# A change to a kernel

A Trainium2 kernel in Tile. Each change is traced through the code before it is run; then its result is given, and at the end why.

## The inputs

From the reference program:

~~~python
D_MODEL = 2048
BATCH = 1
SEQ = 512
DEPTH = 1
D_MIX = D_MODEL
D_LRU = D_MIX // 2
D_RWKV = D_MIX - D_LRU
LRU_HEADS = 4
LRU_HEAD_DIM = D_LRU // LRU_HEADS
CONV_WIDTH = 4
LRU_C = 8.0
RWKV_HEAD_DIM = 64
RWKV_HEADS = D_RWKV // RWKV_HEAD_DIM
W_LORA = 64
A_LORA = 64
G_LORA = 160
RWKV_PROJ_W = 3 * D_RWKV + W_LORA + A_LORA + G_LORA
IN_W = 2 * D_LRU + RWKV_PROJ_W
D_FF = -(-8 * D_MODEL // (3 * 256)) * 256
N_MOD = 6
RMS_EPS = 1e-6
GN_EPS = 64e-5
L2_EPS = 1e-12
kernel_name = "hybrid_rglru_rwkv7_adaln_layer"
_IN_SPLITS = [D_LRU, 2 * D_LRU]
_RWKV_SPLITS = [int(s) for s in np.cumsum([D_RWKV, D_RWKV, D_RWKV, W_LORA, A_LORA])]
_first_inputs = setup_inputs
~~~

The reference program's inputs, by name, type and shape:

~~~text
x: float32 [1, 512, 2048]
c: float32 [1, 2048]
w_ada: float32 [1, 2048, 12288]
b_ada: float32 [1, 12288]
norm_mix_g: float32 [1, 2048]
w_in: float32 [1, 2048, 5408]
conv_w: float32 [1, 4, 1024]
conv_b: float32 [1, 1024]
lru_wa: float32 [1, 4, 256, 256]
lru_ba: float32 [1, 1024]
lru_wx: float32 [1, 4, 256, 256]
lru_bx: float32 [1, 1024]
lru_lambda: float32 [1, 1024]
rwkv_mu: float32 [1, 3360]
rwkv_w0: float32 [1, 1024]
rwkv_w2: float32 [1, 64, 1024]
rwkv_a0: float32 [1, 1024]
rwkv_a2: float32 [1, 64, 1024]
rwkv_g2: float32 [1, 160, 1024]
rwkv_k_k: float32 [1, 1024]
rwkv_k_a: float32 [1, 1024]
rwkv_r_k: float32 [1, 16, 64]
rwkv_ln_g: float32 [1, 1024]
rwkv_ln_b: float32 [1, 1024]
w_out: float32 [1, 2048, 2048]
norm_ffn_g: float32 [1, 2048]
w_gu: float32 [1, 2048, 11264]
w_down: float32 [1, 5632, 2048]
final_norm_g: float32 [2048]
~~~

## The kernel

This version passes the check below. Parts that the changes do not touch are left out, as marked.

~~~python
from contextlib import ExitStack
import numpy as np
import concourse.bass as bass
import concourse.tile as tile
from concourse import mybir
F32 = mybir.dt.float32
BF16 = mybir.dt.bfloat16
F32R = mybir.dt.float32r
AF = mybir.ActivationFunctionType
ALU = mybir.AluOpType
AX = mybir.AxisListType
PSUM = bass.MemoryType.PSUM
DRAM = bass.MemoryType.DRAM
P = 128
S = 512
D = 2048
KT = D // P
D_LRU = 1024
D_FF = 5632
FT = D_FF // P
NPAIR = 8
NCH = 8
C = 64
# ... lines 24 to 55 left out
def _constants():
# ... lines 57 to 66 left out
    con[:, _COFF["xinit"]:][:, :P] = (
        np.arange(32)[None, :, None] == 8 * np.arange(4)[None, None, :] + r).reshape(P, P)
# ... lines 69 to 72 left out
class Layer:
    def __init__(self, ctx, tc, ins, out):
        self.ctx, self.tc, self.nc, self.i, self.out = ctx, tc, tc.nc, ins, out
    def vec(self, name, j=0):
        o = _VOFF[name] + j
        return self.vecs[:, o:o + 1]
# ... lines 79 to 81 left out
    def ps(self, tag):
        return self.psum.tile([P, S], F32, tag=tag, name=f"ps_{tag}", bufs=self.psb[tag])
    def split_into(self, hi, lo, src):
        nc = self.nc
        nc.scalar.copy(out=hi, in_=src)
        nc.vector.tensor_tensor(out=lo, in0=src, in1=hi.bitcast(F32), op=ALU.subtract)
    def open_weights(self, ctx, name, cols, raw, split):
        self.wp = ctx.enter_context(self.tc.tile_pool(name=name, bufs=2))
        self.wc, self.wb = cols, (raw, split)
    def load_split(self, src, n):
        raw = self.wp.tile([P, self.wc], F32, tag="raw", name="wraw", bufs=self.wb[0])
        self.nc.sync.dma_start(out=raw[:, :n], in_=src)
        hi = self.wp.tile([P, self.wc], F32R, tag="whi", name="whi", bufs=self.wb[1])
        lo = self.wp.tile([P, self.wc], F32R, tag="wlo", name="wlo", bufs=self.wb[1])
        with self.tc.high_priority():
            self.split_into(hi[:, :n], lo[:, :n], raw[:, :n])
        return hi, lo
    def mm3(self, ps, w, x, start, stop):
        mm = self.nc.tensor.matmul
        mm(ps, lhsT=w[0], rhs=x[0], start=start, stop=False)
        mm(ps, lhsT=w[0], rhs=x[1], start=False, stop=False)
        self.pe = mm(ps, lhsT=w[1], rhs=x[0], start=False, stop=stop).ins
    def gemm_steps(self, ps, src, acts):
        nk = len(acts)
        kp = self.wc // P
        for k0 in range(0, nk, kp):
            kn = min(kp, nk - k0)
            hi, lo = self.load_split(src[:, k0 * P:(k0 + kn) * P], kn * P)
            for k in range(kn):
                sl = slice(k * P, (k + 1) * P)
                self.mm3(ps, (hi[:, sl], lo[:, sl]), acts[k0 + k], k0 + k == 0, k0 + k == nk - 1)
                yield
    def gemm(self, *args):
        for _ in self.gemm_steps(*args):
            pass
    def weave(self, streams, filler):
        t = 0.0
        live = [[g, 0.0, None] for g in streams]
        fcond = None
        while live:
            for st in live:
                if st[1] <= t and (st[2] is None or st[2]()):
                    try:
                        with self.tc.issue_after(self.pe):
                            dur, lat, st[2] = next(st[0])
                        t += dur
                        st[1] = t + lat
                    except StopIteration:
                        live.remove(st)
                    break
            else:
                if filler is not None and (fcond is None or fcond()):
                    try:
                        fcond = next(filler)
                        t += 0.65
                    except StopIteration:
                        filler = None
                else:
                    t = min(st[1] for st in live if st[2] is None or st[2]())
    def mod_pair(self, j):
# ... lines 142 to 149 left out
        nc.vector.tensor_tensor(out=self.mod[:, j:j + 17:16], in0=part, in1=self.vecs[:, o:o + 17:16],
                                op=ALU.add)
    def mod_steps(self, js, pool, tags):
        nc = self.nc
        n = len(js)
        part = self.small.tile([P, n, 4], F32, tag="adaparts", name="adaparts", bufs=1)
        for h in range(4):
            sl = slice(h * S, (h + 1) * S)
            cb = pool.tile([P, S], F32, tag=tags[0], name="cbq", bufs=tags[1])
            nc.sync.dma_start(out=cb, in_=self.csilu[:, sl].to_broadcast([P, S]))
            for m, j in enumerate(js):
                t = pool.tile([P, S], F32, tag=tags[2], name="adaq", bufs=tags[3])
                nc.sync.dma_start(out=t, in_=self.i["w_ada"][j, :, sl])
                nc.vector.scalar_tensor_tensor(out=t, in0=t, scalar=1.0, in1=cb, op0=ALU.mult,
                                               op1=ALU.mult, accum_out=part[:, m, h:h + 1])
                yield
        dst = self.mod[:, js[0]:js[0] + n]
        nc.vector.tensor_reduce(out=dst, in_=part, op=ALU.add, axis=AX.X)
        o = _VOFF["b_ada"] + js[0]
        nc.vector.tensor_tensor(out=dst, in0=dst, in1=self.vecs[:, o:o + n], op=ALU.add)
    def mod_cols(self, *args):
        for _ in self.mod_steps(*args):
            pass
    def mod_scale(self, col, sc, g):
        self.nc.vector.scalar_tensor_tensor(
            out=col, in0=self.mod[:, sc:sc + 1], scalar=1.0, in1=g, op0=ALU.add, op1=ALU.mult)
    def square(self, acc, x, k, pool):
        if k == 0:
            self.nc.scalar.activation(out=acc, in_=x, func=AF.Square)
        else:
            t = pool.tile([P, S], F32, tag="ft", name="sqt", bufs=2)
            self.nc.scalar.activation(out=t, in_=x, func=AF.Square)
            self.nc.vector.tensor_tensor(out=acc, in0=acc, in1=t, op=ALU.add)
    def norm(self, acc, tag):
        nc = self.nc
        ps = self.ps(tag)
        for j in range(4):
            nc.tensor.matmul(ps[:, j:j + 1], lhsT=acc[:, j * P:(j + 1) * P], rhs=self.ones[:, 0:1],
                             start=True, stop=True)
        t = self.small.tile([P, 4], F32, tag="rstd", name="rstd", bufs=1)
        nc.scalar.activation(out=t, in_=ps[:, 0:4], func=AF.Sqrt, scale=1.0 / D, bias=self.eps[:, 0:1])
        nc.vector.reciprocal(out=t, in_=t)
        ps = self.ps(tag)
        for j in range(4):
            sl = slice(j * P, (j + 1) * P)
            nc.vector.tensor_scalar(out=acc[:, sl], in0=self.con("ident"), scalar1=t[:, j:j + 1],
# ... lines 196 to 220 stand in the diff
        self.y = [None] * 16
        self.ydram = [self.dram.tile([P, S], F32, name=f"y{j}") for j in range(16)]
        self.cons = self.const.tile([P, NCON], F32, name="cons")
        self.vecs = self.const.tile([P, NVEC], F32, name="vecs")
        self.mod = self.const.tile([P, 96], F32, name="mod")
        self.cols = self.const.tile([P, 32], F32, name="cols")
        self.eps = self.const.tile([P, 2], F32, name="eps")
        self.ones = self.const.tile([P, P], F32, name="ones")
        nc.gpsimd.memset(self.ones, 1.0)
        nc.gpsimd.memset(self.eps[:, 0:1], RMS_EPS)
        nc.gpsimd.memset(self.eps[:, 1:2], GN_EPS)
        self.after_project = None
        self.mixing()
        self.channel()
    def open_ada(self, ctx):
        self.ada = ctx.enter_context(self.tc.tile_pool(name="ada", bufs=2))
        self.cbc = self.ada.tile([P, D], F32, name="cbc", tag="cbc", bufs=1)
    def load_c(self):
# ... lines 239 to 241 left out
        for j in range(4):
            sl = slice(j * S, (j + 1) * S)
            ps = self.ps("mm")
            nc.tensor.matmul(ps, lhsT=self.ones[0:1, :], rhs=row[:, sl], start=True, stop=True)
            nc.scalar.activation(out=self.cbc[:, sl], in_=ps, func=AF.Silu)
    def mixing(self):
        nc, tc, i = self.nc, self.tc, self.i
        rctx = self.ctx.enter_context(ExitStack())
        self.mix_setup(rctx)
        with ExitStack() as ctx:
            self.open_ada(ctx)
            with tc.tile_pool(name="xs", bufs=1) as xs:
                self.rpool = xs
                xt = [xs.tile([P, S], F32, name=f"x{k}") for k in range(KT)]
                acc = xs.tile([P, S], F32, name="sqacc")
                for k in range(KT):
                    nc.sync.dma_start(out=xt[k], in_=i["x"][:, k])
                    self.square(acc, xt[k], k, xs)
# ... lines 260 to 264 left out
                nc.vector.tensor_scalar(out=self.omm, in0=self.vecs[:, o:o + 27], scalar1=-1.0, scalar2=1.0,
                                        op0=ALU.mult, op1=ALU.add)
                rstd = acc
                nc.scalar.copy(out=rstd, in_=self.norm(acc, "mm"))
                self.h = []
                ps7 = [self.ps(t) for t in ("mm", "mm", "gr", "gr", "st", "ch", "ch")]
                more = [i["w_in2"][0]] + [i["w_in1"][m] for m in range(3)]
                part = [xs.tile([P, S], F32, name=f"part{e}") for e in range(4)]
                def quarter(e, q, tag="y"):
# ... lines 274 to 276 left out
                    hi, lo = self.load_split(more[e][:, q * S:(q + 1) * S], S)
                    for k in range(4):
                        sl = slice(k * P, (k + 1) * P)
                        self.mm3(ps, (hi[:, sl], lo[:, sl]), self.h[4 * q + k], q + k == 0, k == 3)
                    if q < 3:
                        nc.scalar.copy(out=part[e], in_=ps)
                    return ps
                for k in range(KT):
                    self.mod_pair(k)
                    if k == 5:
# ... lines 287 to 293 stand in the diff
                        for m in range(n):
                            sl = slice(m * P, (m + 1) * P)
                            self.mm3(ps7[4 * z + m], (hi[:, sl], lo[:, sl]), self.h[k], k == 0, k == KT - 1)
                    if k % 4 == 3 and k < KT - 1:
                        for e in range(4):
                            quarter(e, k // 4)
                for m in range(3):
                    self.lora_act(m, ps7[m], xs)
                kvr = [self.mix(ps7[3 + m], m, 0) for m in range(3)]
                u1 = quarter(0, 3)
                kvr1 = [self.mix(quarter(1 + m, 3, "mm"), m, 1) for m in range(3)]
# ... lines 305 to 308 left out
    def rwkv_weave(self, kvr0, kvr1, u0):
# ... lines 310 to 312 left out
        self.done = {"main": 0, "built": 0, "inv": 0, "chunks": 0, "out": 0, "gate": 0}
        done = self.done
        def kvr(pr):
            new = []
            for m in range(3):
                ps = self.ps("mm")
                yield from self.gemm_steps(ps, i["w_in1"][3 * pr - 3 + m], self.h)
                if done["built"] < 2 * (pr - 1):
                    yield lambda: done["built"] >= 2 * (pr - 1)
                new.append(self.mix(ps, m, pr))
            self.kvr.append(new)
        def filler():
            for _ in self.lru_conv(0, u0):
                pass
            yield from self.lru_gelu(0, self.rw, ("t4", "t5", 1))
            yield from self.lru_gates(0)
            self.lru_out(0)
            for pr in range(2, NPAIR):
                j = pr // 2
                if pr % 2 == 0:
                    yield from self.lru_conv(j)
                    yield from kvr(pr)
                    yield from self.lru_gates(j)
                else:
                    yield from kvr(pr)
# ... lines 338 to 344 stand in the diff
            yield from self.project(self.ya, 1, "mm")
        def mods():
            for j in range(32, 64 + 4, 16):
                for _ in self.mod_steps(range(j, min(j + 16, 64 + 4)), self.rw, ("cbq", 1, "adaq", 2)):
                    yield 0, MODLAT[j // 16 - 2], None
                done["gate"] = 1
        def mains():
            for pr in range(NPAIR):
                yield 0, 0, lambda: done["built"] >= 2 * pr and len(self.kvr) > pr and done["out"] >= pr - 1
                yield from self.rwkv_main(pr)
        def halves(hf):
            for pr in range(NPAIR):
                yield 0, 0, lambda: (done["main"] > pr and done["built"] == 2 * pr + hf
                                     and done["chunks"] >= NCH * (pr - 1) + 4 * hf + 4)
                yield from self.rwkv_half(pr, hf)
        def chains():
            for pr in range(NPAIR):
                yield 0, 0, lambda: done["inv"] > 2 * pr
                yield from self.rwkv_chain(pr)
        self.filler = filler()
        self.weave([chains(), halves(0), halves(1), mains(), mods()], self.filler)
    def load_y(self, k, pool, fp=None):
        t = self.y[k]
        if t is None:
            if fp is None:
                t = self.wp.tile([P, self.wc], F32, tag="raw", name="yraw", bufs=self.wb[0])[:, :S]
# ... lines 371 to 378 stand in the diff
        for m in range(KT):
            p = self.ps(tags[m % len(tags)])
            yield from self.gemm_steps(p, self.i["w_out"][half, m], ys)
            self.nc.vector.scalar_tensor_tensor(
                out=self.x1[m], in0=p, scalar=self.mod[:, 32 + m:33 + m], in1=self.x1[m],
                op0=ALU.mult, op1=ALU.add)
            if self.after_project is not None:
                self.after_project(m)
    def mix_setup(self, ctx):
        nc = self.nc
        self.mx = ctx.enter_context(self.tc.tile_pool(name="mix", bufs=1))
# ... lines 390 to 394 left out
    def shift_mix(self, ps, mu, j, tag, pool=None):
        nc = self.nc
        t = (pool or self.mx).tile([P, S], F32, tag=tag, name=f"mix_{tag}", bufs=2)
        muc = self.vec(mu, j)
        o = _VOFF[mu] + j - _VOFF["mu_lora"]
        nc.scalar.activation(out=t, in_=ps, func=AF.Identity, scale=self.omm[:, o:o + 1])
        nc.vector.scalar_tensor_tensor(out=t[:, 1:], in0=ps[:, :S - 1], scalar=muc, in1=t[:, 1:],
                                       op0=ALU.mult, op1=ALU.add)
        return t
    def rwkv_setup(self, ctx):
        nc, tc = self.nc, self.tc
        self.rw = ctx.enter_context(tc.tile_pool(name="rw", bufs=1))
# ... lines 407 to 412 left out
        for nm in ("b", "k", "a", "bt", "v", "xt"):
# ... lines 414 to 417 left out
    def lora_act(self, m, ps, pool):
        nc = self.nc
        t = self.shift_mix(ps, "mu_lora", m, "ft", pool)
# ... lines 421 to 423 left out
        mv = pool.tile([P, S], F32, tag="lo", name="lora_mv", bufs=1)
        if m == 0:
            wr, ar = slice(0, 64), slice(64, 128)
            nc.scalar.activation(out=t[wr], in_=t[wr], func=AF.Tanh)
            moves = [(self.lw, wr, ar, 1), (self.la, ar, wr, 1)]
        else:
            nc.scalar.activation(out=t, in_=t, func=AF.Sigmoid)
            nc.scalar.copy(out=self.ls[0:32], in_=t[0:32])
            g = slice(96, 128)
            moves = [(self.ls, g, slice(32, 64), 0), (self.ls, g, slice(64, 96), 1)]
        for d, src, dst, low in moves:
            if d is not self.ls or not low:
                nc.scalar.copy(out=d[src], in_=t[src])
            if low:
                nc.vector.tensor_tensor(out=t[src], in0=t[src], in1=d[src].bitcast(F32), op=ALU.subtract)
            nc.sync.dma_start(out=mv[dst], in_=t[src])
            nc.scalar.copy(out=d[dst], in_=mv[dst])
    def full(self, tag, bufs=1):
        return self.rw.tile([P, S], F32, tag=tag, name=f"rw_{tag}", bufs=bufs)
    def rwkv_main(self, pr):
        nc, rw, full = self.nc, self.rw, self.full
        mm = nc.tensor.matmul
        tt, stt = nc.vector.tensor_tensor, nc.vector.scalar_tensor_tensor
        k, v, r = self.kvr[pr]
        raw = full("t3")[:, :256]
        nc.sync.dma_start(out=raw, in_=self.i["lora_w"][pr][:, :256])
        whi, wlo = (rw.tile([P, 256], F32R, tag="lw" + n, name="rw_lw" + n) for n in "hl")
        self.split_into(whi, wlo, raw)
        yield 0, 3.5, None
        def lora(ps, j, x):
            rows, cols = slice(64 * j, 64 * j + 64), slice(j * P, j * P + P)
            mm(ps, lhsT=whi[:, cols], rhs=x, start=True, stop=False)
            mm(ps, lhsT=wlo[rows, cols], rhs=x[rows], start=False, stop=True)
        ps = self.ps("st")
        lora(ps, 0, self.lw)
        sg = full("t1")
        nc.scalar.activation(out=sg, in_=ps, func=AF.Sigmoid, bias=self.vec("rwkv_w0", pr))
        ps = self.ps("gr")
        lora(ps, 1, self.la)
        a = full("a")
        nc.scalar.activation(out=a, in_=ps, func=AF.Sigmoid, bias=self.vec("rwkv_a0", pr))
        yield 0.86, LM1, None
        cum = full("t2")
        nc.vector.tensor_tensor_scan(out=cum, data0=self.keep, data1=sg, initial=0.0,
                                     op0=ALU.mult, op1=ALU.add)
# ... lines 469 to 477 left out
        nc.scalar.activation(out=kk, in_=k, func=AF.Identity, scale=self.vec("rwkv_k_k", pr))
        sq = full("t1")
        nc.scalar.activation(out=sq, in_=kk, func=AF.Square)
        ps = self.ps("st")
        mm(ps, lhsT=self.con("bones"), rhs=sq, start=True, stop=True)
        ss = full("t2")
# ... lines 484 to 487 left out
        stt(out=q, in0=q, scalar=-0.5, in1=ss, op0=ALU.mult, op1=ALU.mult)
        stt(out=kk, in0=q, scalar=1.5, in1=kk, op0=ALU.add, op1=ALU.mult)
        tt(out=kk, in0=kk, in1=rn, op=ALU.mult)
        ka1 = full("t1")
        nc.vector.tensor_scalar(out=ka1, in0=a, scalar1=-1.0, scalar2=self.vec("rwkv_k_a", pr),
                                op0=ALU.add, op1=ALU.mult)
        stt(out=k, in0=ka1, scalar=1.0, in1=k, op0=ALU.add, op1=ALU.mult)
        rk = full("t2")
        stt(out=rk, in0=r, scalar=self.vec("rwkv_r_k", pr), in1=k, op0=ALU.mult, op1=ALU.mult)
        yield 0.85, LM2, None
        ps = self.ps("st")
        mm(ps, lhsT=self.con("bones"), rhs=rk, start=True, stop=True)
        bv = full("bv", 2)
        tt(out=bv, in0=v, in1=ps, op=ALU.mult)
        tt(out=a, in0=a, in1=kk, op=ALU.mult)
        self.pairs.append((k, v, r, kk, a, pb, pi, pcs, bv, []))
        self.done["main"] += 1
        yield 0.85, LM3, None
    def rwkv_half(self, pr, hf):
        nc, rw = self.nc, self.rw
        mm = nc.tensor.matmul
        tt, stt = nc.vector.tensor_tensor, nc.vector.scalar_tensor_tensor
# ... lines 510 to 515 left out
        stt(out=ar[:, :, :C], in0=pb[:, 4 * hf:4 * hf + 4, :C], scalar=-1.0, in1=half(kk, hf),
            op0=ALU.mult, op1=ALU.mult)
        tt(out=ar[:, :, C:], in0=pb[:, 4 * hf:4 * hf + 4, 1:], in1=half(r, hf), op=ALU.mult)
        for g in range(2):
            rows, cols = slice(g * C, g * C + C), slice(g * C, g * C + C)
# ... lines 521 to 525 left out
        pv = self.ps("st").rearrange("p (c x) -> p c x", x=P)
# ... lines 527 to 531 left out
        for g in range(2):
            rows, cols = slice(g * C, g * C + C), slice(g * C, g * C + C)
            nc.scalar.copy(out=bvv[rows, :, cols], in_=pv[rows, :, :C])
        ps = self.ps("gr")
# ... lines 536 to 539 left out
        tt(out=gb, in0=pv, in1=gm.unsqueeze(1).to_broadcast([P, 4, P]), op=ALU.mult)
# ... lines 541 to 543 left out
        stt(out=d, in0=gb[:, :, 32:64], scalar=self.m01[:, 1:2], in1=d, op0=ALU.mult, op1=ALU.add)
        ps = self.ps("gr")
# ... lines 546 to 548 left out
        for g in range(2):
            rows, cols = slice(g * C, g * C + C), slice(g * C, g * C + C)
# ... lines 551 to 553 left out
        tt(out=rkt, in0=pv[:, :, C:], in1=gm[:, C:].unsqueeze(1).to_broadcast([P, 4, C]), op=ALU.mult)
# ... lines 555 to 557 left out
            ps = self.ps("st")
# ... lines 559 to 569 left out
    def rwkv_chain(self, pr):
        nc, rw, full = self.nc, self.rw, self.full
        mm = nc.tensor.matmul
        tt, stt = nc.vector.tensor_tensor, nc.vector.scalar_tensor_tensor
        pcs, bv, parts = self.pairs[pr][-3:]
        lw = self.i["lora_w"][pr]
        def small(tag, bufs=2):
# ... lines 577 to 580 left out
        raw = small("w", 1)
        nc.sync.dma_start(out=raw, in_=lw[:, 256:384])
        nc.scalar.copy(out=ws, in_=raw)
        tt(out=ws[32:64], in0=raw[32:64], in1=ws[32:64].bitcast(F32), op=ALU.subtract)
        yps = self.ps("y")
        sbd = None
        for c in range(NCH):
# ... lines 588 to 591 left out
            ba, bt, bvv, xt = (self.bd[n][hf][:, cc] for n in ("a", "bt", "v", "xt"))
            ps = self.ps("ch")[:, :P]
# ... lines 594 to 599 left out
            ps = self.ps("ch")[:, :P]
# ... lines 601 to 606 left out
                ps = self.ps("ch")[:, :P]
# ... lines 608 to 628 left out
        ps = self.ps("ch")
        mm(ps, lhsT=self.con("bones"), rhs=q, start=True, stop=True)
# ... lines 631 to 634 left out
        stt(out=q, in0=ps, scalar=self.eps[:, 1:2], in1=q, op0=ALU.add, op1=ALU.mult)
        nc.vector.tensor_scalar(out=q, in0=q, scalar1=-0.5, scalar2=1.5, op0=ALU.mult, op1=ALU.add)
        stt(out=y, in0=yps, scalar=self.vec("rwkv_ln_g", pr), in1=rn, op0=ALU.mult, op1=ALU.mult)
        tt(out=y, in0=y, in1=q, op=ALU.mult)
        stt(out=y, in0=y, scalar=self.vec("rwkv_ln_b", pr), in1=bv, op0=ALU.add, op1=ALU.add)
        ps = self.ps("ch")
        mm(ps, lhsT=wg, rhs=self.lg, start=True, stop=False)
        mm(ps, lhsT=ws, rhs=self.ls, start=False, stop=True)
        tt(out=y, in0=y, in1=ps, op=ALU.mult)
# ... lines 644 to 646 left out
    def inverse(self, hf, dg, gb):
        nc, rw = self.nc, self.rw
        mm = nc.tensor.matmul
        tt = nc.vector.tensor_tensor
        at = rw.tile([P, 32, 32], F32, tag=f"at{hf}", name="rw_at")
# ... lines 652 to 656 left out
        for s in range(31):
# ... lines 658 to 660 left out
            tt(out=x[:, s + 1:, :j], in0=x[:, s + 1:, :j], in1=pr[:, :n, :j], op=ALU.add)
        xn = rw.tile([P, 32, 4], F32, tag=f"at{hf}", name="rw_xn")
# ... lines 663 to 666 left out
        xt = self.bd["xt"][hf]
        for g in range(4):
            rows = slice(g * 32, g * 32 + 32)
            nc.gpsimd.tensor_scalar(out=xt[rows, :, rows], in0=xs[rows], scalar1=1.0,
                                    scalar2=None, op0=ALU.mult)
        yield 0, INVLAT, None
        ps = self.ps("gr").rearrange("p (c x) -> p c x", x=P)
        for c in range(4):
            for g in range(2):
                q0, q1 = slice(g * C, g * C + 32), slice(g * C + 32, g * C + C)
                mm(ps[q1, c, :32], lhsT=gb[q0, c, 32:C], rhs=xn[q0, :, c], start=True, stop=True)
        rt = rw.tile([P, 4, 32], F32, tag=f"x{hf}", name="rw_rt")
        for g in range(2):
            q1 = slice(g * C + 32, g * C + C)
            nc.scalar.copy(out=rt[q1], in_=ps[q1, :, :32])
        yield 0.43, HOP, None
        ps = self.ps("gr").rearrange("p (c x) -> p c x", x=P)
        for c in range(4):
            for g in range(2):
                q0, q1 = slice(g * C, g * C + 32), slice(g * C + 32, g * C + C)
                mm(ps[q0, c, :32], lhsT=rt[q1, c, :], rhs=xs[q1, c, :], start=True, stop=True)
        for g in range(2):
            q0, q1 = slice(g * C, g * C + 32), slice(g * C + 32, g * C + C)
            nc.scalar.copy(out=xt[q0, :, q1], in_=ps[q0, :, :32])
        yield 0.43, 1.4, None
        self.done["inv"] += 1
    def lru_setup(self, ctx):
        nc = self.nc
        self.lp = ctx.enter_context(self.tc.tile_pool(name="lru", bufs=2))
# ... lines 696 to 699 left out
        ts, tt = nc.vector.tensor_scalar, nc.vector.tensor_tensor
        ts(out=n, in0=lam, scalar1=-1.0, scalar2=None, op0=ALU.mult)
        tt(out=e, in0=lam, in1=n, op=ALU.min)
        nc.scalar.activation(out=e, in_=e, func=AF.Exp)
        ts(out=d, in0=e, scalar1=2.0, scalar2=None, op0=ALU.add)
        nc.vector.reciprocal(out=d, in_=d)
        tt(out=z, in0=e, in1=d, op=ALU.mult)
        tt(out=q, in0=z, in1=z, op=ALU.mult)
        nterm = 9
        ts(out=s, in0=q, scalar1=2.0 / (2 * nterm - 1), scalar2=2.0 / (2 * nterm - 3),
           op0=ALU.mult, op1=ALU.add)
        for j in range(nterm - 3, -1, -1):
            tt(out=s, in0=s, in1=q, op=ALU.mult)
            ts(out=s, in0=s, scalar1=2.0 / (2 * j + 1), scalar2=None, op0=ALU.add)
        tt(out=s, in0=s, in1=z, op=ALU.mult)
        ts(out=n, in0=n, scalar1=0.0, scalar2=None, op0=ALU.max)
        tt(out=s, in0=s, in1=n, op=ALU.add)
# ... lines 717 to 719 left out
    def lru_conv(self, j, pss=None):
        nc, lp = self.nc, self.lp
        stt = nc.vector.scalar_tensor_tensor
        act = nc.scalar.activation
        us, uh = self.lru_u = [], []
        for m in range(2):
# ... lines 726 to 728 left out
            else:
                ps = self.ps("mm")
                yield from self.gemm_steps(ps, self.i["w_in2"][4 * j + m - 1], self.h)
            u = lp.tile([P, S], F32, tag="u", name="lru_u", bufs=2)
            act(out=u, in_=ps, func=AF.Identity, scale=self.vec("conv_w", 4 * ct + 3),
                bias=self.vec("conv_b", ct))
            for d in (1, 2, 3):
                stt(out=u[:, d:], in0=ps[:, :S - d], scalar=self.vec("conv_w", 4 * ct + 3 - d),
                    in1=u[:, d:], op0=ALU.mult, op1=ALU.add)
            hi = lp.tile([P, S], F32R, tag="uhi", name="lru_uhi", bufs=2)
            lo = lp.tile([P, S], F32R, tag="ulo", name="lru_ulo", bufs=2)
            self.split_into(hi, lo, u)
            us.append(u)
            uh.append((hi, lo))
    def lru_gates(self, j):
        nc, lp = self.nc, self.lp
        tt, stt = nc.vector.tensor_tensor, nc.vector.scalar_tensor_tensor
# ... lines 746 to 749 left out
        for m in range(2):
            ct = 2 * j + m
            for g in range(2):
                ps = self.ps("mm")
                for k in range(2):
                    sl = slice(k * 256 + m * P, k * 256 + (m + 1) * P)
                    self.mm3(ps, (wg[g][0][:, sl], wg[g][1][:, sl]), uh[k], k == 0, k == 1)
                    yield
                t = lp.tile([P, S], F32, tag=f"g{g}", name=f"lru_g{g}", bufs=2 - g)
                act(out=t, in_=ps, func=AF.Sigmoid, bias=self.vec(("lru_ba", "lru_bx")[g], ct))
                g2[g].append(t)
        self.lru_y = g2[0]
        for m in range(2):
# ... lines 763 to 768 left out
            stt(out=th, in0=r, scalar=1.0, in1=th, op0=ALU.add, op1=ALU.mult)
            act(out=th, in_=th, func=AF.Sqrt)
            nc.gpsimd.memset(th[:, 0:1], 1.0)
            tt(out=ig, in0=ig, in1=us[m], op=ALU.mult)
            tt(out=ig, in0=ig, in1=th, op=ALU.mult)
            nc.vector.tensor_tensor_scan(out=r, data0=a, data1=ig, initial=0.0, op0=ALU.mult, op1=ALU.add)
    def lru_gelu(self, j, pool, tags):
        self.lru_g = []
        for m in range(2):
            ps = self.ps("mm")
            yield from self.gemm_steps(ps, self.i["w_in2"][4 * j + m + 1], self.h)
            t = pool.tile([P, S], F32, tag=tags[m], name="lru_ge", bufs=tags[2])
            self.nc.scalar.activation(out=t, in_=ps, func=AF.Gelu_apprx_tanh)
            self.lru_g.append(t)
    def lru_out(self, j):
        nc = self.nc
        for m in range(2):
            r = self.lru_y[m]
            nc.vector.tensor_tensor(out=r, in0=r, in1=self.lru_g[m], op=ALU.mult)
            if j < 3:
                nc.sync.dma_start(out=self.ydram[2 * j + m], in_=r)
            else:
# ... lines 791 to 857 stand in the diff
def _pack(inp):
    a = {n: np.asarray(v) for n, v in inp.items()}
    col = lambda v: np.ascontiguousarray(np.asarray(v).reshape(-1, P).T)
    o = {}
    o["x"] = np.ascontiguousarray(a["x"][0].T.reshape(KT, P, S).transpose(1, 0, 2))
    o["c"] = np.ascontiguousarray(a["c"])
    o["w_ada"] = np.ascontiguousarray(a["w_ada"][0].T).reshape(96, P, D)
    w = a["w_in"][0]
    lru, gate, rwkv = w[:, :1024], w[:, 1024:2048], w[:, 2048:]
    rr, kk, vv = rwkv[:, :1024], rwkv[:, 1024:2048], rwkv[:, 2048:3072]
    lo = rwkv[:, 3072:]
    tile_of = lambda m, j: m[:, j * P:(j + 1) * P]
    first = [lo[:, 0:128], lo[:, 128:256], lo[:, 160:288]] + [tile_of(m, 0) for m in (kk, vv, rr)] + [
        tile_of(lru, 0)]
    o["w_in0"] = np.ascontiguousarray(np.concatenate(first, axis=1).reshape(KT, P, 896))
    o["w_in1"] = _tiles(np.concatenate([tile_of(m, j) for j in range(1, 8) for m in (kk, vv, rr)], axis=1))
    o["w_in2"] = _tiles(np.concatenate(
        [tile_of(m, 2 * j + z) for j in range(4) for m in (lru, gate) for z in range(2)][1:], axis=1))
    lw = np.stack([a["lru_wa"][0], a["lru_wx"][0]], axis=1)
    o["lru_w"] = np.ascontiguousarray(lw.reshape(4, 2, 2, P, 256).transpose(0, 1, 3, 2, 4)).reshape(4, 2, P, 512)
    z = np.zeros((4, P, 1024), np.float32)
    for h in range(2):
        z[0, 64 * h:64 * h + 64] = a["rwkv_w2"][0]
        z[1, 64 * h:64 * h + 64] = a["rwkv_a2"][0]
    for h in range(1, 4):
        z[2, 32 * h:32 * h + 32] = a["rwkv_g2"][0][128:]
    z[3] = a["rwkv_g2"][0][:128]
    o["lora_w"] = np.ascontiguousarray(z.reshape(4, P, 8, P).transpose(2, 1, 0, 3)).reshape(8, P, 512)
    wo = a["w_out"][0]
    o["w_out"] = np.stack([_tiles(wo[1024:]), _tiles(wo[:1024])])
# ... lines 888 to 895 stand in the diff
    v["conv_w"] = np.ascontiguousarray(a["conv_w"][0].T.reshape(8, P, 4).transpose(0, 2, 1))
    ml = mu[3072:]
    v["mu_lora"] = np.concatenate([ml[0:128], ml[128:256], ml[160:288]])
    v["mu_r"], v["mu_k"], v["mu_v"] = mu[:1024], mu[1024:2048], mu[2048:3072]
    o["vecs"] = np.ascontiguousarray(np.concatenate([col(v[n]) for n, _ in _VEC], axis=1))
    o["cons"] = _constants()
    return o
def kernel(**inputs):
    import concourse.bacc as bacc
    from concourse.bass_utils import run_bass_kernel_spmd
    arrays = _pack(inputs)
    nc = bacc.Bacc("TRN2", target_bir_lowering=False, num_devices=1)
    ins = {n: nc.dram_tensor(f"in_{n}", a.shape, F32, kind="ExternalInput").ap() for n, a in arrays.items()}
    out = nc.dram_tensor("out_y", (P, KT, S), F32, kind="ExternalOutput").ap()
    with tile.TileContext(nc) as tc, ExitStack() as ctx:
        Layer(ctx, tc, ins, out).run()
    r = run_bass_kernel_spmd(nc, [{f"in_{n}": a for n, a in arrays.items()}], core_ids=[0])
    y = np.asarray(r.results[0]["out_y"]).reshape(P, KT, S)
    return np.ascontiguousarray(y.transpose(1, 0, 2).reshape(D, S).T).reshape(1, S, D)
~~~

## The check

Each version is built for the chip and then run in the instruction-level simulator with its race detector on. The run must end, and the outputs must be finite and agree with the reference within bounds. A version can fail by a data race, a semaphore race, a deadlock, NaN or inf, wrong values, a read of memory that it has not written, or a refusal by the build. The simulator fills memory that was never written with NaN and refuses most reads of bytes that still belong to an earlier tile. Tile gives a tile its slot at its first write; tiles of one tag take their slots in the order in which the code first writes them, while other ready work may be reordered; a deadlock over slots is found when the kernel is built.

## Change 1, to the kernel above

~~~diff
--- before.py
+++ after.py
@@ -196,25 +196,28 @@
                                     scalar2=None, op0=ALU.mult)
             nc.tensor.matmul(ps[:, sl], lhsT=self.ones, rhs=acc[:, sl], start=True, stop=True)
         return ps
-    def modulate(self, x, col, rstd, sh, lo=None):
+    def quad_view(self, k, name, dtype):
+        if k % 4 == 0:
+            self.quad[name] = self.big.tile([P, 4, S], dtype, tag="h", name=name)
+        return self.quad[name][:, k % 4]
+    def modulate(self, k, x, col, rstd, sh):
         nc = self.nc
         t = self.rpool.tile([P, S], F32, tag="ft", name="modt", bufs=2)
         nc.vector.scalar_tensor_tensor(out=t, in0=x, scalar=col, in1=rstd, op0=ALU.mult, op1=ALU.mult)
-        hi = self.big.tile([P, S], F32R, tag="h", name="hhi")
-        if lo is None:
-            lo = self.big.tile([P, S], F32R, tag="h", name="hlo")
+        hi, lo = self.quad_view(k, "hhi", F32R), self.quad_view(k, "hlo", F32R)
         nc.scalar.activation(out=hi, in_=t, func=AF.Identity, bias=sh)
-        self.last = nc.vector.scalar_tensor_tensor(out=lo, in0=t, scalar=sh, in1=hi.bitcast(F32),
-                                                   op0=ALU.add, op1=ALU.subtract).ins
+        nc.vector.scalar_tensor_tensor(out=lo, in0=t, scalar=sh, in1=hi.bitcast(F32),
+                                       op0=ALU.add, op1=ALU.subtract)
         return hi, lo
     def run(self):
         nc, tc, ctx = self.nc, self.tc, self.ctx
         i = self.i
         self.const = ctx.enter_context(tc.tile_pool(name="const", bufs=1))
         self.small = ctx.enter_context(tc.tile_pool(name="small", bufs=2))
-        self.big = ctx.enter_context(tc.tile_pool(name="big", bufs=32))
-        self.open_weights(ctx, "wm", 512, 3, 3)
-        self.wm = self.wp
+        self.big = ctx.enter_context(tc.tile_pool(name="big", bufs=8))
+        self.quad = {}
+        self.wmctx = ExitStack()
+        self.open_weights(self.wmctx, "wm", 512, 3, 3)
         self.psum = ctx.enter_context(tc.tile_pool(name="psum", bufs=1, space=PSUM))
         self.dram = ctx.enter_context(tc.tile_pool(name="ydram", bufs=1, space=DRAM))
         self.psb = {"mm": 2, "st": 1, "gr": 2, "ch": 2, "y": 1}
@@ -287,7 +290,7 @@
                         self.csilu = self.dram.tile([1, D], F32, name="csilu")
                         nc.sync.dma_start(out=self.csilu, in_=self.cbc[0:1, :])
                     self.mod_scale(self.cols[:, k:k + 1], 16 + k, self.vec("norm_mix_g", k))
-                    self.h.append(self.modulate(xt[k], self.cols[:, k:k + 1], rstd, self.mod[:, k:k + 1]))
+                    self.h.append(self.modulate(k, xt[k], self.cols[:, k:k + 1], rstd, self.mod[:, k:k + 1]))
                     for z in range(2):
                         n = 4 - z
                         hi, lo = self.load_split(i["w_in0"][k][:, z * S:z * S + n * P], n * P)
@@ -338,7 +341,11 @@
                     yield from self.lru_gelu(j, self.lp, ("u", "u", 2))
                     self.lru_out(j)
             self.ya = [self.load_y(k, self.big) for k in range(8)]
-            self.x1 = [self.big.tile([P, S], F32, tag="h", name="x1") for k in range(KT)]
+            self.x1, self.x1q = [], []
+            for k in range(KT):
+                self.x1.append(self.quad_view(k, "x1", F32))
+                if k % 4 == 0:
+                    self.x1q.append(self.quad["x1"])
             for k in range(KT):
                 nc.sync.dma_start(out=self.x1[k], in_=i["x"][:, k])
             yield lambda: done["gate"]
@@ -371,8 +378,11 @@
             else:
                 t = fp.tile([P, S], F32, tag="ft", name="yraw", bufs=2)
             self.nc.sync.dma_start(out=t, in_=self.ydram[k])
-        hi = pool.tile([P, S], F32R, tag="h", name="yhi")
-        lo = pool.tile([P, S], F32R, tag="h", name="ylo")
+        if pool is self.big:
+            hi, lo = self.quad_view(k, "yhi", F32R), self.quad_view(k, "ylo", F32R)
+        else:
+            hi = pool.tile([P, S], F32R, tag="h", name="yhi")
+            lo = pool.tile([P, S], F32R, tag="h", name="ylo")
         self.split_into(hi, lo, t)
         return hi, lo
     def project(self, ys, half, *tags):
@@ -791,67 +801,272 @@
                 self.y[2 * j + m] = r
     def channel(self):
         nc, tc, i = self.nc, self.tc, self.i
-        stt, tt = nc.vector.scalar_tensor_tensor, nc.vector.tensor_tensor
-        act = nc.scalar.activation
+        stt = nc.vector.scalar_tensor_tensor
         ctx = self.ctx
-        yp = ctx.enter_context(tc.tile_pool(name="yb", bufs=16))
-        fp = ctx.enter_context(tc.tile_pool(name="fp", bufs=2))
-        self.rpool = fp
+        self.wmctx.close()
+        self.open_weights(ctx, "wf", 1024, 10, 3)
+        self.fq = fq = ctx.enter_context(tc.tile_pool(name="fq", bufs=2))
+        self.acc = acc = fq.tile([P, S], F32, name="sqacc", bufs=1)
+        self.x1d = [self.dram.tile([P, S], F32, name=f"x1d{m}") for m in range(KT)]
         tags = ("mm", "st", "gr")
-        nps = [0]
         xt = self.x1
-        def ps():
-            nps[0] += 1
-            return self.ps(tags[nps[0] % 3])
-        acc = fp.tile([P, S], F32, name="sqacc", bufs=1)
-        yb = [self.load_y(k, yp, fp) for k in range(8, 16)]
-        for _ in self.filler:
-            pass
-        self.after_project = lambda m: self.square(acc, xt[m], m, fp)
-        mods = self.mod_steps(range(64 + 4, 80), fp, ("ft", 2, "shi", FT // 4))
-        for n, _ in enumerate(self.project(yb, 0, *tags)):
-            if n % 2 == 0:
-                next(mods, 0)
-        for _ in mods:
-            pass
-        self.open_weights(ctx, "wf", 1024, 2, 3)
+        with ExitStack() as pctx:
+            yp = pctx.enter_context(tc.tile_pool(name="yb", bufs=16))
+            fp = pctx.enter_context(tc.tile_pool(name="fp", bufs=2))
+            yb = [self.load_y(k, yp, fp) for k in range(8, 16)]
+            for _ in self.filler:
+                pass
+            def done(m):
+                self.square(acc, xt[m], m, fp)
+                nc.sync.dma_start(out=self.x1d[m], in_=xt[m])
+            self.after_project = done
+            mods = self.mod_steps(range(64 + 4, 80), fp, ("ft", 2, "ad", 4))
+            for n, _ in enumerate(self.project(yb, 0, *tags)):
+                if n % 2 == 0:
+                    next(mods, 0)
+            for _ in mods:
+                pass
         for k in range(KT):
             self.mod_scale(self.cols[:, 16 + k:17 + k], 64 + k, self.vec("norm_ffn_g", k))
         rstd = self.norm(acc, "ch")
-        h = [self.modulate(xt[k], self.cols[:, 16 + k:17 + k], rstd, self.mod[:, 48 + k:49 + k],
-                           yp.tile([P, S], F32R, tag="h", name="hlo")) for k in range(KT)]
-        last = self.last
-        NC = 4
-        FC = FT // NC
-        for cf in range(NC):
-            s = []
-            for f in range(FC):
-                m = cf * FC + f
-                pg, pu = ps(), ps()
-                self.gemm(pg, i["w_gu"][2 * m], h)
-                self.gemm(pu, i["w_gu"][2 * m + 1], h)
-                t = fp.tile([P, S], F32, tag="ft", name="sil", bufs=2)
-                act(out=t, in_=pg, func=AF.Silu)
-                tt(out=t, in0=t, in1=pu, op=ALU.mult)
-                hi = fp.tile([P, S], F32R, tag="shi", name="shi", bufs=FC)
-                lo = fp.tile([P, S], F32R, tag="slo", name="slo", bufs=FC)
-                self.split_into(hi, lo, t)
-                s.append((hi, lo))
-            if cf == 0:
-                with self.tc.issue_after(last):
-                    self.mod_cols(range(80, 96), self.wm, ("raw", 3, "raw", 3))
-            for m in range(KT):
-                p = ps()
-                self.gemm(p, i["w_down"][cf, m], s)
-                stt(out=xt[m], in0=p, scalar=self.mod[:, 80 + m:81 + m], in1=xt[m],
-                    op0=ALU.mult, op1=ALU.add)
-                if cf == NC - 1:
-                    self.square(acc, xt[m], m, fp)
+        self.cp = ctx.enter_context(tc.tile_pool(name="cp", bufs=6))
+        self.ev = ctx.enter_context(tc.tile_pool(name="ev", bufs=2))
+        chunks = [(0, 8), (16, 7), (30, 7)]
+        self.sd, where = {}, {}
+        for c, (base, n) in enumerate(chunks):
+            for e in range(2):
+                for j in range(2):
+                    w = min(4, n - 4 * j)
+                    t = self.sd[c, e, j] = self.dram.tile([P, w, S], F32, name=f"s{c}{e}{j}")
+                    for z in range(w):
+                        where[base + e * n + 4 * j + z] = t[:, z]
+        quads = [self.x1q[q] for q in range(4)]
+        def modulate(q, side):
+            sl = slice(side * 256, side * 256 + 256)
+            for z in range(4):
+                k = 4 * q + z
+                v = quads[q][:, z, sl]
+                stt(out=v, in0=v, scalar=self.cols[:, 16 + k:17 + k], in1=rstd[:, sl],
+                    op0=ALU.mult, op1=ALU.mult)
+                nc.scalar.activation(out=v, in_=v, func=AF.Identity, bias=self.mod[:, 48 + k:49 + k])
+        def view(q, side):
+            return quads[q][:, :, side * 256:side * 256 + 256]
+        pool_tt = nc.gpsimd.tensor_tensor
+        s1 = []
+        def from_h(p):
+            if p == 1:
+                modulate(0, 0)
+                modulate(1, 0)
+                return [view(0, 0), view(1, 0)]
+            if p == 2:
+                modulate(2, 0)
+                modulate(3, 0)
+                return [view(2, 0), view(3, 0)]
+            if p == 6:
+                for j in range(2):
+                    modulate(j, 1)
+                    modulate(2 + j, 1)
+                    t = self.staging()
+                    pool_tt(out=t, in0=view(j, 1), in1=view(2 + j, 1), op=ALU.subtract)
+                    pool_tt(out=view(j, 1), in0=view(j, 0), in1=view(j, 1), op=ALU.subtract)
+                    pool_tt(out=view(j, 0), in0=t, in1=view(j, 0), op=ALU.subtract)
+                    s1.append(t)
+                return [view(0, 0), view(1, 0)]
+            if p == 5:
+                return s1
+            if p == 7:
+                for j in range(2):
+                    pool_tt(out=view(2 + j, 0), in0=view(2 + j, 0), in1=view(j, 0), op=ALU.add)
+                return [view(0, 1), view(1, 1)]
+            return [view(2, p == 4), view(3, p == 4)]
+        def from_s(c):
+            n = chunks[c][1]
+            kept = []
+            def load(e, side, j):
+                t = self.staging()[:, :min(4, n - 4 * j)]
+                nc.sync.dma_start(out=t, in_=self.sd[c, e, j][:, :, side * 256:side * 256 + 256])
+                return t
+            def get(p):
+                if p == 5:
+                    return kept
+                r = []
+                for j in range(2):
+                    if p in (1, 2, 4):
+                        r.append(load(p != 1, p == 4, j))
+                    elif p == 6:
+                        t, u = load(0, 1, j), load(1, 1, j)
+                        pool_tt(out=t, in0=t, in1=u, op=ALU.subtract)
+                        u = load(0, 0, j)
+                        pool_tt(out=u, in0=t, in1=u, op=ALU.subtract)
+                        kept.append(t)
+                        r.append(u)
+                        v = load(1, 0, j)
+                        pool_tt(out=v, in0=v, in1=u, op=ALU.add)
+                        nc.sync.dma_start(out=self.s4[j][:, :v.shape[1]], in_=v)
+                    elif p == 7:
+                        t, u = load(0, 0, j), load(0, 1, j)
+                        pool_tt(out=t, in0=t, in1=u, op=ALU.subtract)
+                        r.append(t)
+                    else:
+                        t = self.staging()[:, :min(4, n - 4 * j)]
+                        nc.sync.dma_start(out=t, in_=self.s4[j][:, :t.shape[1]])
+                        r.append(t)
+                return r
+            return get
+        self.s4 = [self.dram.tile([P, 4, 256], F32, name=f"s4{j}") for j in range(2)]
+        def gu_end(m, g, u):
+            nc.scalar.activation(out=g, in_=g, func=AF.Silu)
+            nc.vector.tensor_tensor(out=g, in0=g, in1=u, op=ALU.mult)
+            nc.sync.dma_start(out=where[m], in_=g)
+        last = {}
+        def down_end(c):
+            def end(m, g, u):
+                for t, k in ((g, m), (u, m + 8)):
+                    x = fq.tile([P, S], F32, tag="x1", name="x1t", bufs=2)
+                    nc.sync.dma_start(out=x, in_=self.x1d[k])
+                    stt(out=x, in0=t, scalar=self.mod[:, 80 + k:81 + k], in1=x, op0=ALU.mult, op1=ALU.add)
+                    if c == len(chunks) - 1:
+                        self.square(acc, x, k, fq)
+                        last[k] = x
+                    if c < len(chunks) - 1 or m < 7:
+                        nc.sync.dma_start(out=self.x1d[k], in_=x)
+            return end
+        def gu_src(m):
+            a, b = i["w_gu"][2 * m], i["w_gu"][2 * m + 1]
+            return a[:, :1024], b[:, :1024], a[:, 1024:], b[:, 1024:]
+        def down_src(c):
+            base, n = chunks[c]
+            lo, mid, hi = base * P, (base + n) * P, (base + 2 * n) * P
+            def src(m):
+                a, b = i["w_down"][m], i["w_down"][m + 8]
+                return a[:, lo:mid], b[:, lo:mid], a[:, mid:hi], b[:, mid:hi]
+            return src
+        stages = [dict(n=8, count=FT, src=gu_src, get=from_h, end=gu_end, ops={})]
+        for c in range(len(chunks)):
+            stages.append(dict(n=chunks[c][1], count=8, src=down_src(c), get=from_s(c), end=down_end(c), ops={}))
+        mods = self.mod_steps(range(80, 96), fq, ("ft", 2, "x1", 2))
+        self.ngroup = 0
+        order = (1, 2, 6, 5, 7, 4, 3)
+        g0, g1 = self.group(stages[0], 0), self.group(stages[0], 1)
+        for p in order[:-1]:
+            self.operands(stages[0], p)
+            next(g0)
+            next(g1)
+        self.operands(stages[0], 3)
+        for _ in g0:
+            pass
+        held = g1
+        for z, st in enumerate(stages):
+            nxt = stages[z + 1] if z + 1 < len(stages) else None
+            for m in range(2 if z == 0 else 0, st["count"]):
+                g = self.group(st, m)
+                final = m == st["count"] - 1
+                for p in order[:-1]:
+                    next(g)
+                    if p == 1:
+                        for _ in held:
+                            pass
+                        if m == 0 and z:
+                            self.operands(st, 3)
+                    if final and nxt is not None:
+                        self.operands(nxt, p)
+                    if z == 0 and m >= 4 and p in (6, 4):
+                        next(mods, 0)
+                held = g
+        for _ in mods:
+            pass
+        for q in range(4):
+            for k in range(4 * q, 4 * q + 4):
+                v = self.quad_view(k, "xend", F32)
+                if k not in (7, 15):
+                    nc.sync.dma_start(out=v, in_=self.x1d[k])
+                    last[k] = v
+        for _ in held:
+            pass
         rstd = self.norm(acc, "ch")
-        for k in range(KT):
-            stt(out=xt[k], in0=xt[k], scalar=self.vec("final_norm_g", k), in1=rstd,
+        for k in (7, 15, *[k for k in range(KT) if k not in (7, 15)]):
+            stt(out=last[k], in0=last[k], scalar=self.vec("final_norm_g", k), in1=rstd,
                 op0=ALU.mult, op1=ALU.mult)
-            nc.sync.dma_start(out=self.out[:, k], in_=xt[k])
+            nc.sync.dma_start(out=self.out[:, k], in_=last[k])
+    def staging(self):
+        t = self.wp.tile([P, self.wc], F32, tag="raw", name="stage", bufs=self.wb[0])
+        return t.rearrange("p (k n) -> p k n", n=256)
+    def operands(self, stage, p):
+        at = {1: 0, 2: 2, 6: 4, 5: 6, 7: 8, 4: 10, 3: 12}[p]
+        out = []
+        for j, src in enumerate(stage["get"](p)):
+            if 4 <= at + j < 10:
+                t = self.cp.tile([P, 4, S], F32R, tag="c", name="comb")
+            else:
+                t = self.big.tile([P, 4, S], F32R, tag="h", name="comb")
+            n = src.shape[1]
+            t = t.rearrange("p k n -> p (k n)").rearrange("p (h k n) -> p h k n", h=2, n=256)
+            self.split_into(t[:, 0, :n], t[:, 1, :n], src)
+            out.append(t)
+        stage["ops"][p] = out
+    def group(self, stage, m):
+        nc, tc = self.nc, self.tc
+        tt, pool_tt = nc.vector.tensor_tensor, nc.gpsimd.tensor_tensor
+        n = stage["n"]
+        N = n * P
+        par = self.ngroup % 2
+        self.ngroup += 1
+        raw = []
+        for src in stage["src"](m):
+            t = self.wp.tile([P, self.wc], F32, tag="raw", name="wraw", bufs=self.wb[0])[:, :N]
+            raw.append(t)
+        for z in (0, 2, 1, 3):
+            nc.sync.dma_start(out=raw[z], in_=stage["src"](m)[z])
+        b11, b12, b21, b22 = raw
+        def product(ps, p, w, start):
+            with tc.high_priority():
+                hi = self.wp.tile([P, self.wc], F32R, tag="whi", name="whi", bufs=self.wb[1])
+                lo = self.wp.tile([P, self.wc], F32R, tag="wlo", name="wlo", bufs=self.wb[1])
+                self.split_into(hi[:, :N], lo[:, :N], w)
+            ops = stage["ops"][p]
+            for k in range(n):
+                sl = slice(k * P, k * P + P)
+                o = ops[k // 4]
+                self.mm3(ps, (hi[:, sl], lo[:, sl]), (o[:, 0, k % 4], o[:, 1, k % 4]), start and k == 0, k == n - 1)
+        def copy(ps, tag):
+            t = self.ev.tile([P, 256], F32, tag=tag, name="ev_" + tag, bufs=1)
+            nc.scalar.copy(out=t, in_=ps)
+            return t
+        g = self.ev.tile([P, S], F32, tag="g", name="ev_g")
+        u = self.ev.tile([P, S], F32, tag="u", name="ev_u")
+        r1 = self.ps("mm")[:, :256]
+        product(r1, 1, b11, True)
+        a = copy(r1, "a")
+        yield
+        r2 = self.ps("gr")[:, :256]
+        product(r2, 2, b21, True)
+        tt(out=g[:, :256], in0=r2, in1=a, op=ALU.add)
+        yield
+        with tc.high_priority():
+            pool_tt(out=b11, in0=b11, in1=b12, op=ALU.add)
+            t2 = self.wp.tile([P, self.wc], F32, tag="t2", name="t2", bufs=1)[:, :N]
+            tt(out=t2, in0=b11, in1=b22, op=ALU.add)
+        product(r1, 6, t2, False)
+        b = copy(r1, "b")
+        yield
+        r4 = self.ps(("st", "y")[par])[:, :256]
+        product(r4, 5, b11, True)
+        yield
+        with tc.high_priority():
+            pool_tt(out=b12, in0=b12, in1=b22, op=ALU.add)
+        product(r1, 7, b12, False)
+        c = copy(r1, "c")
+        tt(out=u[:, 256:], in0=r4, in1=c, op=ALU.subtract)
+        yield
+        with tc.high_priority():
+            tt(out=b21, in0=t2, in1=b21, op=ALU.add)
+        r3 = self.ps("ch")[:, :256]
+        product(r3, 4, b21, True)
+        tt(out=g[:, 256:], in0=r3, in1=c, op=ALU.add)
+        yield
+        product(r4, 3, b22, False)
+        tt(out=u[:, :256], in0=r4, in1=b, op=ALU.subtract)
+        stage["end"](m, g, u)
 def _tiles(w, mt=None):
     k, m = w.shape
     return np.ascontiguousarray(w.reshape(k // P, P, m // P, P).transpose(2, 1, 0, 3)).reshape(m // P, P, k)
@@ -888,8 +1103,7 @@
     g = a["w_gu"][0]
     gu = _tiles(g).reshape(2, FT, P, D)
     o["w_gu"] = np.ascontiguousarray(gu.transpose(1, 0, 2, 3)).reshape(2 * FT, P, D)
-    wd = a["w_down"][0]
-    o["w_down"] = np.stack([_tiles(wd[c * 1408:(c + 1) * 1408]) for c in range(4)])
+    o["w_down"] = _tiles(a["w_down"][0])
     mu = a["rwkv_mu"][0]
     v = {n: a[n][0] for n, _ in _VEC if n in a and n != "final_norm_g"}
     v["final_norm_g"] = a["final_norm_g"]
~~~

### Trace

1. The diff, hunk by hunk.
- `quad_view` and `modulate`: hi, lo, x1 and y become views of `[P, 4, S]` tiles, pool `big`, tag `h`, with a new tile at each k%4==0.
- `run`: `big` goes from 32 slots of [P,S] to 8 slots of [P,4,S]. `wm` is opened in its own stack `wmctx`.
- `mixing`: passes k to `modulate`.
- `filler`: x1 becomes four quads, listed in `x1q`.
- `load_y`: quad views when the pool is `big`.
- `channel`: closes `wm`, opens `wf` (wc 1024, raw 10, split 3), `fq`, `yb`, `fp`, then `cp` (tag `c`, 6) and `ev`. It adds DRAM tiles `x1d`, `sd` and `s4`.
- `from_h`, `from_s`, `operands` and `group`: a seven-product scheme on 256-column halves, with PSUM tags mm, gr, st/y and ch.
- `_pack`: `w_down` becomes one tiled array.

2. Quads during mixing. k=0 creates hhi and hlo, and so do k=4, 8 and 12: eight tiles in eight slots. At k=5 `quad_view` returns column 1 of the second tile. Bytes are 8*4*512*4 = 64 KiB, the same as 32*2 KiB. In the filler, ya takes two yhi and two ylo quads, and x1 takes four more. That is eight again, all after the last gemm on `self.h`. Each tile is written before it is read. This closes at ya=4 plus x1=4.

3. Is the algebra right? Let A11, A12 be the K halves on columns 0..255, and A21, A22 the same on 256..511. `gu_src` returns a-low, b-low, a-high, b-high, which are B11, B12, B21, B22.
- Operands: p6 is A21-A22-A11, p5 is A21-A22, p7 is A11-A21, p3 is A12+p6 and p4 is A22.
- Weights: p6 uses T=B11+B12+B22, p5 uses B11+B12, p7 uses B12+B22, p4 uses T+B21 and p3 uses B22.
- c = P1+P6+P7 = A21*B11 - A22*T, so P4+c = A21*B11+A22*B21, the gate's right half.
- P5-c = A21*B12+A22*B22, the up projection's right half.
- P5+P3-b, with b=P1+P6, gives A11*B12+A12*B22, the up projection's left half.
- P1+P2 is the gate's left half.

All four agree.

4. Does the in-place update in `from_h` destroy a value too soon? At p=6, j=0: t takes view(0,1)-view(2,1). Then view(0,1) becomes view(0,0)-view(0,1), still with the old view(0,0). Then view(0,0) becomes t-view(0,0). The p=1 operand was split out of view(0,0) earlier in program order. At p=7 view(2,0) gains p6, after p=2 was split. These pool operations read SBUF tiles only. The Trainium skill's PSUM page bars GpSimd from PSUM, and no `pool_tt` operand is a PSUM view. This closes.

5. PSUM accumulation. r1 is started by p1 with `start and k == 0`, then p6 and p7 pass False and add to the same columns. r2, r3 and r4 start their own banks. r1 is copied to a, b and c between products, and the PSUM page allows a synchronised read of a partial sum. r4 alternates st and y, because the held group's p3 is still to come, and the tags differ for m and m+1. `gr` has two slots. No clash is seen.

6. Down-projection indices. Chunks (0,8), (16,7), (30,7) cover 16+14+14=44 tiles. For c=1, e=1, j=1, z=2 the index is 16+7+4+2=29, and chunk 2 begins at 30. `sd` widths are 4,4 or 4,3, and `split_into` uses `n = src.shape[1]`. The `s4` write and read both use width min(4, n-4j). The addressing closes.

7. Is the filler safe across `self.wmctx.close()`? `gemm_steps` holds hi and lo from `wm` across its `yield`, and `for _ in self.filler` may resume it after the close. Whether the weave leaves the filler in the middle of a four-step block depends on latency constants and lines that are left out. This stays a possible fault, with no verdict drawn from it.

8. Space in `channel` after `yb` and `fp` close: big 64, wf 40+24+4=68, fq about 10, cp 48, ev 8+3=11, together 201 KiB of about 208. `NCON` is left out, so the total cannot be formed.

9. Slots of `big`, tag `h`, at the start of stage 0. The ya quads are released after the filler's projection. The four x1 quads stay, since `quads = [self.x1q[q] for q in range(4)]` is modulated in place and read by `from_h`. The condition `4 <= at + j < 10` sends p6, p5 and p7 (4..9) to `cp`, exactly six tiles. p1 (0,1), p2 (2,3), p4 (10,11) and p3 (12,13) go to `big`.

10. The slots in write order:
- p1 takes two: 4 quads + 2 = 6 live.
- p2 takes two: 8 live, full.
- p6, p5 and p7 fill `cp` with 6 of 6. The p7 split is the last read of quads 0 and 1, so `big` falls to 6: p1 x2, p2 x2, quads 2 and 3.
- p4 reads `view(2, True)` and `view(3, True)` and takes two: 8 live, full. Quads 2 and 3 are not released, because p3 still reads their side 0.
- p3, j=0: `t = self.big.tile(...)` needs a slot at its first write, `nc.scalar.copy(out=hi, in_=src)`, where src is view(2,0) of quad 2.

11. Could one of the eight be free by then? p1, p2 and p4 are kept in `stage["ops"]` and read by every group up to m=43 through `ops = stage["ops"][p]`. Quad 3 is read by p3 j=1, which is written after j=0. Quad 2 is read by the very copy that needs the slot, and by the subtract after it. So the ninth tile waits for a release that depends on its own write or on later ones.

12. Is there an escape through staging, as for p5? p5 returns `s1`, which lives in `raw`, but the last line of `from_h` returns `[view(2, p == 4), view(3, p == 4)]` directly, so p3's source is the quad itself. Nor can reordering help: p4 and p3 share a tag whose first writes follow code order, and the groups that would end p1, p2 and p4 need p3 in each group, down to `product(r4, 3, b22, False)`. The cycle holds on every schedule.

13. Later stages, briefly. In `from_s` the sources are staging tiles and each new pair replaces an old stage's pair whose last product has been issued, with p3 made after the held group drains. The count there is 8 of 8 with no source inside `big`. Only the first stage is over by a slot.

14. Weighing. The algebra, indices and PSUM groups hold. The filler's held weight tiles and the near-full SBUF are possible faults resting on unseen lines. The slot cycle on `big` at operand 3 of stage 0 is certain: six operand tiles plus two live source quads fill eight slots, and a ninth is asked for by the instruction that reads one of them. The forecast is a deadlock over slots, found when the kernel is built.

Verdict before the run: it deadlocks (chance of passing: 5 in 100).

### Result

The version deadlocked.

~~~text
DeadlockException: Deadlock detected!
Tile ev_b_10614 (needed by I-10615, InstTensorCopy from kernel.py::1033) is waiting for a slot of tag 'b' of pool 'ev' (bufs=1); all of that tag's slots are held by ev_b_10581.
Tile comb_10820 (needed by I-10821, InstTensorCopy from kernel.py::86) is waiting for a slot of tag 'h' of pool 'big' (bufs=8); all of that tag's slots are held by comb_10334, comb_10337, comb_10438, comb_10441, comb_10752, comb_10755, x1_8168, x1_8169.
Tile whi_10932 (needed by I-10934, InstTensorCopy from kernel.py::86) is waiting for a slot of tag 'whi' (without tag= or offset=, a tile's tag is its name) of pool 'wf' (bufs=3); all of that tag's slots are held by whi_10721, whi_10826, whi_10899.
Tile wraw_11315 (needed by I-11320, InstDMACopy from kernel.py::1019) is waiting for a slot of tag 'raw' of pool 'wf' (bufs=10); all of that tag's slots are held by wraw_10858, wraw_10859, wraw_10860, wraw_10861, wraw_11086, wraw_11087, wraw_11088, wraw_11089, wraw_11314, wraw_11316.
Tile x1t_21260 (needed by I-21261, InstDMACopy from kernel.py::926) is waiting for a slot of tag 'x1' of pool 'fq' (bufs=2); all of that tag's slots are held by x1t_21027, x1t_21031.
If the tiles on a line above must be live at the same time, raise bufs= for their tag or give some of them another tag.
  line 1124, in kernel: with tile.TileContext(nc) as tc, ExitStack() as ctx:
~~~

## Trying a fix

Steps 9 to 12 found this fault: comb_10820 is operand 3's first tile, and the eight holders in `big` are the p1, p2 and p4 pairs (10334 to 10755) plus quads x1_8168 and x1_8169. The other four lines only queue behind it.

~~~diff
--- before.py
+++ after.py
@@ -853,5 +853,5 @@
             return quads[q][:, :, side * 256:side * 256 + 256]
         pool_tt = nc.gpsimd.tensor_tensor
-        s1 = []
+        s1, s3 = [], []
         def from_h(p):
             if p == 1:
@@ -877,7 +877,11 @@
             if p == 7:
                 for j in range(2):
-                    pool_tt(out=view(2 + j, 0), in0=view(2 + j, 0), in1=view(j, 0), op=ALU.add)
+                    t = self.staging()
+                    pool_tt(out=t, in0=view(2 + j, 0), in1=view(j, 0), op=ALU.add)
+                    s3.append(t)
                 return [view(0, 1), view(1, 1)]
-            return [view(2, p == 4), view(3, p == 4)]
+            if p == 3:
+                return s3
+            return [view(2, 1), view(3, 1)]
         def from_s(c):
             n = chunks[c][1]
~~~

Operand 3 now reads two staging tiles, so quads 2 and 3 end with the p4 split and hand over their slots: `big` peaks at eight. In `raw`, eight weight tiles and two staging tiles make ten; `s1` ends at p5 before `s3` starts. No space is added. The single `b` slot still needs the first group's p3 ahead of the second's p7, which reordering should allow. Faults hidden behind the deadlock, such as the filler's weights, keep this short of certain. Chance of passing: 77 in 100.

The patched version stopped with an error in the simulator.

~~~text
RuntimeError: I-10557: start=False matmul into ps_mm_10350 outside an open accumulation group in that PSUM bank (none started, already stopped, or the data belongs to another group): missing start=True?
~~~

### A second try, on top of the first

The first try's fault is gone: the version builds, and another fault that the deadlock hid now shows in simulation. ps_mm_10350 is the first group's `r1`. `product(r1, 1, b11, True)` ends with `k == n - 1` as its stop, which closes the accumulation group. After the copy to `a`, `product(r1, 6, t2, False)` starts nothing, and I-10557 adds into the closed group. Product 7 repeats this in `r1`, and product 3 in `r4` after product 5. Each call needs its own start and stop, with the running sum kept elsewhere. Leaving groups open would instead rest on reads amid a group. One SBUF tile can hold P1, then P1+P6, then P1+P6+P7, and the left half of `u` can keep P5-b until P3. Three slots of `a` replace `a`, `b` and `c`.

~~~diff
--- before.py
+++ after.py
@@ -1034,5 +1034,5 @@
                 self.mm3(ps, (hi[:, sl], lo[:, sl]), (o[:, 0, k % 4], o[:, 1, k % 4]), start and k == 0, k == n - 1)
         def copy(ps, tag):
-            t = self.ev.tile([P, 256], F32, tag=tag, name="ev_" + tag, bufs=1)
+            t = self.ev.tile([P, 256], F32, tag=tag, name="ev_" + tag, bufs=3)
             nc.scalar.copy(out=t, in_=ps)
             return t
@@ -1051,15 +1051,16 @@
             t2 = self.wp.tile([P, self.wc], F32, tag="t2", name="t2", bufs=1)[:, :N]
             tt(out=t2, in0=b11, in1=b22, op=ALU.add)
-        product(r1, 6, t2, False)
-        b = copy(r1, "b")
+        product(r1, 6, t2, True)
+        tt(out=a, in0=r1, in1=a, op=ALU.add)
         yield
         r4 = self.ps(("st", "y")[par])[:, :256]
         product(r4, 5, b11, True)
+        tt(out=u[:, :256], in0=r4, in1=a, op=ALU.subtract)
         yield
         with tc.high_priority():
             pool_tt(out=b12, in0=b12, in1=b22, op=ALU.add)
-        product(r1, 7, b12, False)
-        c = copy(r1, "c")
-        tt(out=u[:, 256:], in0=r4, in1=c, op=ALU.subtract)
+        product(r1, 7, b12, True)
+        tt(out=a, in0=r1, in1=a, op=ALU.add)
+        tt(out=u[:, 256:], in0=r4, in1=a, op=ALU.subtract)
         yield
         with tc.high_priority():
@@ -1067,8 +1068,8 @@
         r3 = self.ps("ch")[:, :256]
         product(r3, 4, b21, True)
-        tt(out=g[:, 256:], in0=r3, in1=c, op=ALU.add)
+        tt(out=g[:, 256:], in0=r3, in1=a, op=ALU.add)
         yield
-        product(r4, 3, b22, False)
-        tt(out=u[:, :256], in0=r4, in1=b, op=ALU.subtract)
+        product(r4, 3, b22, True)
+        tt(out=u[:, :256], in0=r4, in1=u[:, :256], op=ALU.add)
         stage["end"](m, g, u)
 def _tiles(w, mt=None):
~~~

Every product now opens and closes its own group, and each partial sum is read before the next start overwrites it. The left half of `u` is (P5-b)+P3 and the right half P5-c, the same algebra in another order of rounding. `ev` keeps its size: three 1 KiB slots of `a`. Each vector add reads one PSUM operand. What remains is a fault not yet reached in the later stages or in the filler's weights across the pool's close. Chance of passing: 76 in 100.

The patched version passed the check.

The run confirms that the staging tiles end the slot cycle and that separate PSUM groups end the refusal; the patched version was not run on a chip. It cures both faults for the check, but gives up the sums kept in `r1` and `r4` for vector adds. The slot cycle was a real fault of the program. The second try answers only the simulator's rule on open groups: a chip would have added products 6, 7 and 3 with the old flags. One group with its stop on the last product, which would rest on reads amid a group, was not tried. The three slots of `a` were not tested alone.

## Why change 1 failed

Two rules decide the case.

The first is Tile's, stated in the check: a tile takes its slot at its first write, and tiles of one tag are first written in code order. Before the change each tile of `big` was one `[P, S]` piece, and the old `modulate` put `lo` for the feed-forward part in `yp`, so the sixteen x1 tiles and the sixteen hi tiles fitted the 32 slots.

The second is the simulator's, shown by its error: a matmul with `start=False`, issued as `mm3` issues it, must fall inside an open accumulation group. Before the change each gemm started at its first step and stopped only at `k0 + k == nk - 1`. The new `product` stops after every product, `k == n - 1`, while products 6, 7 and 3 pass `False`. The Trainium skill's PSUM page says that the stop flag has no observable effect on hardware, so this second refusal is the checker's, and a chip would go on accumulating where the bits are set. The deadlock hid it, because the build never reached the simulator.

On a chip. The build stops while the instructions are being ordered, so no program exists and nothing reaches a chip.

The trace in hindsight. The forecast was right, and steps 10 to 12 decided it. Step 5 saw that products 6 and 7 add without a start but passed over the stop at the end of each product; step 14's "PSUM groups hold" is therefore wrong for the check, as the first try's run showed. Step 5 also passed over tag `b`, `bufs=1`, shared by two interleaved groups. That wait stood behind operand 3: the first try kept the single slot, and its version was built. Steps 7 and 8 left two doubts on unseen lines, the filler's weights and the space. The patched version passed with `self.wmctx.close()` and every pool as they were, apart from the tags of `ev`, so neither doubt was a fault that the check could find.

To carry over. When a change turns single tiles into larger shared ones and computes new tiles of the same tag from them, count the live tiles at each first write, including the source that this very write reads. When several products add into one PSUM tile, follow the stop flag as well as the start flag from one product to the next.
